# A change to a kernel

A Trainium2 kernel in raw Bass. Each change is traced through the code before it is run; then its result is given, and at the end why.

## The inputs

From the reference program:

~~~python
D_MODEL = 1024
BATCH = 1
SEQ = 2048
DEPTH = 2
DEC_BATCH = 8
DEC_SEQ = 1
PAST_LEN = 4096
PAGE_SIZE = 128
HEAD_DIM = 64
GROUP_W = D_MODEL // 4
CONV_W = GROUP_W
CONV_K = 3
RWKV_W = GROUP_W
RWKV_HEADS = RWKV_W // HEAD_DIM
LORA_W = 64
LORA_A = 64
RWKV_SHIFT_W = 3 * RWKV_W + LORA_W + LORA_A
MLA_HEADS = GROUP_W // HEAD_DIM
Q_RANK = 256
KV_RANK = 128
NOPE_DIM = 64
ROPE_DIM = 32
V_DIM = HEAD_DIM
MLA_W = MLA_HEADS * V_DIM
N_MEM = 256
MEM_HEADS = 4
MEM_W = MEM_HEADS * HEAD_DIM
D_MIX = CONV_W + RWKV_W + MLA_W + MEM_W
IN_SPLITS = (CONV_W, CONV_W, CONV_W, CONV_W, RWKV_SHIFT_W, RWKV_W, Q_RANK, KV_RANK, ROPE_DIM, MLA_W, MEM_W, MEM_W)
D_IN = 4 * CONV_W + RWKV_SHIFT_W + RWKV_W + Q_RANK + KV_RANK + ROPE_DIM + MLA_W + 2 * MEM_W
RWKV_SPLITS = (RWKV_W, RWKV_W, RWKV_W, LORA_W, LORA_A)
Q_BLOCK = 128
RMS_EPS = 1e-6
LNX_EPS = 64e-5
ROPE_BASE = 10000.0
DECAY_SCALE = 0.6065306597
MLA_SCALE = (NOPE_DIM + ROPE_DIM) ** -0.5
NEG_INF = -1e30
~~~

The reference program's inputs, by name, type and shape:

~~~text
x_prompt: float32 [1, 2048, 1024]
x_sample: float32 [8, 1, 1024]
cache_ckv: float32 [2, 320, 128, 128]
cache_krope: float32 [2, 320, 128, 32]
cache_mem_k: float32 [2, 8, 256, 4, 64]
cache_mem_v: float32 [2, 8, 256, 4, 64]
state_conv: float32 [2, 8, 2, 256]
state_rwkv_shift: float32 [2, 8, 896]
state_rwkv: float32 [2, 8, 4, 64, 64]
page_table: int32 [8, 32]
mem_prompt: float32 [1, 256, 1024]
pre_norm_g: float32 [2, 1024]
post_norm_g: float32 [2, 1024]
w_in: float32 [2, 1024, 3360]
w_out: float32 [2, 1024, 1024]
conv_w: float32 [2, 3, 256]
rwkv_mu: float32 [2, 896]
rwkv_w0: float32 [2, 256]
rwkv_w2: float32 [2, 64, 256]
rwkv_a0: float32 [2, 256]
rwkv_a2: float32 [2, 64, 256]
rwkv_k_k: float32 [2, 256]
rwkv_k_a: float32 [2, 256]
rwkv_r_k: float32 [2, 4, 64]
rwkv_lnx_g: float32 [2, 256]
rwkv_lnx_b: float32 [2, 256]
mla_q_norm_g: float32 [2, 256]
mla_w_uq: float32 [2, 256, 384]
mla_kv_norm_g: float32 [2, 128]
mla_w_uk: float32 [2, 128, 4, 64]
mla_w_uv: float32 [2, 128, 4, 64]
mem_norm_g: float32 [2, 1024]
w_mem_k: float32 [2, 1024, 256]
w_mem_v: float32 [2, 1024, 256]
~~~

## The kernel

This version passes the check below. Parts that the changes do not touch are left out, as marked.

~~~python
from contextlib import ExitStack
import concourse.bass as bass
import numpy as np
from concourse import mybir
F32 = mybir.dt.float32
BF16 = mybir.dt.bfloat16
I32 = mybir.dt.int32
ALU = mybir.AluOpType
ACT = mybir.ActivationFunctionType
AX = mybir.AxisListType.X
MULT, ADD, SUB, POW, MAX, MIN = ALU.mult, ALU.add, ALU.subtract, ALU.pow, ALU.max, ALU.min
P = 128
# ... lines 13 to 15 left out
S = 2048
NS = 8
T = 256
# ... lines 19 to 34 left out
GROUPS = [("wlal", 1792, 128), ("k", 1280, 256), ("r", 1024, 256), ("v", 1536, 256), ("ckv", 2432, 192),
          ("qd", 2176, 256), ("mq", 2848, 256), ("cx", 512, 256), ("cc", 256, 256), ("cb", 0, 256),
          ("cg", 768, 256), ("rg", 1920, 256), ("ag", 2592, 256), ("mg", 3104, 256)]
NG = len(GROUPS)
TILES = [(g, i, 128 * i, min(128, w - 128 * i)) for g, (_, _, w) in enumerate(GROUPS) for i in range((w + 127) // 128)]
NTILES = len(TILES)
BY_ACT = {"wlal", "k", "r", "v", "ckv", "qd", "mq", "cx"}
# ... lines 42 to 52 left out
CONSTS = [("ident", 128), ("bones", 128), ("ones", 128), ("mgram", 192), ("m1t", 64), ("mlev", 6 * 64),
# ... lines 54 to 66 left out
def constants():
# ... lines 68 to 72 left out
    put("ident", (r == q) * 1.0)
    put("bones", (r // 64 == q // 64) * 1.0)
    put("ones", np.ones((P, P)))
# ... lines 76 to 94 left out
class Block:
    def __init__(self, l, block, m=None, e=None):
# ... lines 97 to 106 left out
        self.steps = 0
# ... lines 108 to 111 left out
    def at(self, it, k):
        return it * self.n + (k + self.base)
def build_program(nc, a):
    ctx = ExitStack()
    with ctx:
# ... lines 117 to 129 left out
        sproj = sb("sproj", [P, NTILES, NS])
        mix = sb("mix", [P, 8, T])
        pr = sb("pr", [P, 7, T + 1])
        halo = sb("halo", [P, 7])
        qd = sb("qd", [P, 2, T])
# ... lines 135 to 155 left out
        Ls = sb("Ls", [P, 2, T]); eP = sb("eP", [P, 2, T]); Bp = sb("Bp", [P, 2, T]); Kt = sb("Kt", [P, 2, T])
        bon = sb("bon", [P, 2, T])
        T3 = sb("T3", [P, 2, T])
# ... lines 159 to 178 left out
        PP = [ctx.enter_context(nc.psum_tensor(f"bank{i}", [P, 512], F32)) for i in range(8)]
# ... lines 180 to 183 left out
        flat3 = lambda t: t[:, :, :].rearrange("p a t -> p (a t)")
        flat4 = lambda t: t[:, :, :, :].rearrange("p a b t -> p (a b t)")
        An = [flat3(OO)[:, i * 256:(i + 1) * 256].rearrange("p (h t) -> p h t", h=NH) for i in (0, 1)]
        Om = [flat3(OO)[:, i * 256:(i + 1) * 256].rearrange("p (h t) -> p h t", h=NH) for i in (2, 3)]
        sqn = mix[:, 5:8, :]
# ... lines 189 to 195 left out
        nats = [nat, flat3(T12)[:, 0:768].rearrange("p (a k t) -> p a k t", a=2, k=3)]
        eN, eK = (OO[:, 4 * i:4 * i + 4, :].rearrange("p a t -> p (a t)").rearrange("p (i t) -> p i t", i=2) for i in range(2))
        OT = XX[:, :, :, :].rearrange("p h a t -> p h (a t)")
        ckvN = qd[:, 0, :].rearrange("p (t r) -> p t r", r=R)
# ... lines 200 to 202 left out
        inv64 = T3[:, :, :].rearrange("p a (b d) -> p (a b) d", d=64)
        whole = lambda t: t[:, :, :].rearrange("p a (b q) -> p a b q", b=2)
        PTe = [[whole(t) for t in (T1, T2, T3, eP)],
               [pr[:, 2 * i:2 * i + 2, 1:1 + T].rearrange("p a (b q) -> p a b q", b=2) for i in range(3)] + [whole(Ls)]]
        junk = mix[:, :, :].rearrange("p k t -> p (k t)")
# ... lines 208 to 218 left out
        kTs = [PT[:, 0, :, :].rearrange("p i t -> p (i t)"), PT[:, 1, :, :].rearrange("p i t -> p (i t)"),
               Bp[:, :, :].rearrange("p a t -> p (a t)"), Kt[:, :, :].rearrange("p a t -> p (a t)")]
# ... lines 221 to 244 left out
        T1f, T2f, T3f = (t[:, :, :].rearrange("p a t -> p (a t)") for t in (T1, T2, T3))
# ... lines 246 to 250 left out
        def mx(B):
            return mix if B.prompt else smix
        ident, bones, ones = K("ident"), K("bones"), K("ones")
# ... lines 254 to 284 left out
        s_pj = sig("projected", NTILES, base=1)
        s_pa = sig("projection_read", NTILES)
# ... lines 287 to 300 left out
        s_sq = sig("squares_ready", 3)
        s_sqd = sig("squares_summed", 3)
# ... lines 303 to 335 left out
        s_yr = sig("rwkv_out_read", 4)
# ... lines 337 to 379 left out
        s_dml = sig("decode_memory_loaded", 32)
        s_dm1 = sig("decode_partition_max", 1)
        s_dmt = sig("decode_max_turned", 1)
        s_dmd = sig("decode_max_diagonal", 1)
        s_dmb = sig("decode_max_spread", 1)
        s_dm2 = sig("decode_shifts_ready", 1)
        s_dxe = sig("decode_exponentials", 1)
        s_dv = sig("decode_values_done", 1)
        s_dvc = sig("decode_values_copied", 1)
        s_dvt = sig("decode_values_joined", 1)
        xres, csd = a["xres"], a["cs"]
        blk = ctx.enter_context(nc.Block())
        def prompt_loop(eng, body, l):
            for m in range(NB // 2):
                for e in range(2):
                    body(Block(l, m * 2 + e, m, e), m, e)
        def chunk_of(c, m):
            row, x = c // (m + 1), c % (m + 1)
            return row, x - 1 if x else m, row // 4, row // 2 % 2, row % 2
        def chunk_width(B, c, m):
            _, kc, _, j, _ = chunk_of(c, m)
            return min(KC, (2 * B.block + j + 1) * P - kc * KC)
# ... lines 402 to 410 stand in the diff
            return (steps_before(B.l, B.m, B.e) + (B.m + 1) * 8) // 2
        @blk.sync
        def _(sp):
            for s in begun:
                sp.sem_inc(s.h, 1)
            sp.dma_start(cst[:, :], a["cst"]).then_inc(s_const.h, 16)
            sp.dma_start(fmask[:, :], a["fm"]).then_inc(s_const.h, 16)
            sp.wait_ge(s_const.h, 32)
            for l in range(L):
                sl = bass.ds(l, 1)
                count = [0]
                def put(dst, src):
                    sp.dma_start(dst, src).then_inc(s_lw.h, 16)
                    count[0] += 16
                sp.wait_ge(s_pj.h, s_pj.at(l * NB, 0))
                sp.dma_start(memx, a["mem_prompt"][0].rearrange("(t p) d -> p t d", p=P)).then_inc(s_mtl.h, 16)
                def rows(name, src):
                    n = dict(VECS)[name]
                    sp.dma_start(vecrow[VOFF[name]:VOFF[name] + n, :], src.rearrange("a (n p) -> (a n) p", p=P)).then_inc(s_lvl.h, 16)
                sp.wait_ge(s_vr.h, s_vr.at(l, 0))
                rows("pre", a["pre_norm_g"][sl, :])
                rows("conv", a["conv_w"][sl].rearrange("a k c -> a (k c)"))
# ... lines 433 to 585 left out
        def _(pe):
            def mm(out, lhsT, rhs, start=True, stop=True):
                return pe.matmul(out, lhsT, rhs, start=start, stop=stop, skip_group_check=True)
            def tr(out, in_, w):
                return pe.transpose(out, in_, ident[0:w, 0:w])
            def transpose_rows(sig_in, sig_out, it, tiles, w, k):
                for j in range(tiles):
                    pe.wait_ge(sig_in.h, sig_in.at(it, j + 1))
                    for dt in range(KD):
                        c = (dt % 2) * T + j * P
                        last = tr(PP[dt // 2][:, c:c + w], xn[0:w, dt * P:(dt + 1) * P], w)
                    last.then_inc(sig_out.h, k)
            def turn_x(px, j, k=1, bank=6):
# ... lines 599 to 601 left out
                for dt in range(KD):
                    last = tr(PP[bank + dt // 4][:, (dt % 4) * P:(dt % 4 + 1) * P], xn[:, dt * P:(dt + 1) * P], P)
# ... lines 604 to 606 left out
            def tile(B, t, k0=0, k1=KD):
                g, i, c, f = TILES[t]
                bank = tile_bank(t)
                if k0 == 0:
                    if i == 0:
                        pe.wait_ge(s_wi[g % 2].h, s_wi[g % 2].at(B.ip, loads_of_slot(g)))
                    if f == 64:
                        pe.wait_ge(s_kc.h, s_kc.at(B.ip, 1))
                    if 4 <= t < 15:
                        pe.wait_ge(s_pa.h, s_pa.at(B.ip, t - 3))
                    elif t == 15:
                        pe.wait_ge(s_rw.h, s_rw.at(B.it, 1))
                    elif t in (19, 20):
                        pe.wait_ge(s_krt.h, s_krt.at(B.ip, t - 18))
                    elif t == 25:
                        pe.wait_ge(s_ar[1].h, pairs_done(B))
                    elif t == 26:
                        pe.wait_ge(s_pa.h, s_pa.at(B.ip, t))
                    elif t > 16:
                        pe.wait_ge(s_pa.h, s_pa.at(B.ip, t - 1))
                if f == 64:
                    for k in range(KD):
                        for j in range(2):
                            n = P + j * B.ns
                            last = mm(PP[bank][64 * j:64 * j + 64, 0:n], win[:, g % 2, k, c:c + 64], hT[:, k, j * P:j * P + n], k == 0, k == KD - 1)
                    last.then_inc(s_pj.h, 1)
                    return
                for k in range(k0, k1):
                    last = mm(PP[bank][0:f, 0:T + B.ns], win[:, g % 2, k, c:c + f], hT[:, k, 0:T + B.ns], k == 0, k == KD - 1)
                if k1 == KD:
                    last.then_inc(s_pj.h, 1)
# ... lines 638 to 650 left out
            def rest(B, n):
                for s in range(B.steps, B.steps + n):
                    if s < 16:
                        tile(B, 17 + s // 8, s % 8, s % 8 + 1)
                    elif s < 24:
                        h, t = (s - 16) // 2, s % 2
                        if s % 4 == 0:
                            pe.wait_ge(s_qn.h, s_qn.at(B.it, 1))
                            pe.wait_ge(s_pa.h, s_pa.at(B.ip, 18 + h // 2))
                        q = mm(PP[6 + h // 2][:, (h % 2) * T:(h % 2 + 1) * T], wuq[:, t, h, :], qd[:, t, :], t == 0, t == 1)
                        if s % 4 == 3:
                            q.then_inc(s_qp.h, 1)
                    elif s < 28:
                        h = s - 24
                        if h == 0:
                            pe.wait_ge(s_qpr.h, s_qpr.at(B.it, 1))
                        q = mm(PP[6][64 * (h % 2):64 * (h % 2) + 64, (h // 2) * T:(h // 2 + 1) * T], wukn[:, h * NOPE:(h + 1) * NOPE], ckr[:, :])
                        if h == 3:
                            q.then_inc(s_ql.h, 1)
                    elif s < 32:
                        j = (s - 28) // 2
                        if s == 28:
                            pe.wait_ge(s_qpr.h, s_qpr.at(B.it, 2))
                            pe.wait_ge(s_krr.h, s_krr.at(B.it, 1))
                        if s % 2 == 0:
                            tr(PP[7][:, j * P:(j + 1) * P], ckr[:, j * P:(j + 1) * P], P)
                        else:
                            q = tr(PP[7][:, T + j * RD:T + (j + 1) * RD], krr[:, j * P:(j + 1) * P], RD)
                        if s == 31:
                            q.then_inc(s_kr.h, 1)
                    elif s < 34:
                        if s == 32:
                            pe.wait_ge(s_qla.h, s_qla.at(B.it, 1))
                        q = mm(PP[6][:, (s - 32) * T:(s - 31) * T], ckr[:, (s - 32) * P:(s - 31) * P], wuv[:, :])
                        if s == 33:
                            q.then_inc(s_kr.h, 1)
                    else:
                        tile(B, 19 + (s - 34) // 8, (s - 34) % 8, (s - 34) % 8 + 1)
                B.steps += n
            def lora(B):
                pe.wait_ge(s_of.h, s_of.at(B.ot, 0))
                pe.wait_ge(s_th.h, s_th.at(B.it, 1))
                for r0, bank in ((0, 4), (64, 5)):
                    for p in range(2):
                        last = mm(halves(bank, B.n)[:, p, :], w2a2[r0:r0 + 64, p * P:(p + 1) * P],
                                  pr[r0:r0 + 64, 6, 1:1 + B.n])
                last.then_inc(s_lo.h, 1)
            def key_norms(B):
                pe.wait_ge(s_sq.h, s_sq.at(B.it, 1))
                mm(halves(6, B.n), bones, T2[:, :, 0:B.n]).then_inc(s_sqd.h, 1)
# ... lines 701 to 708 stand in the diff
            def rwkv_chunks(B):
                ip = B.ip
                pe.wait_ge(s_pa.h, s_pa.at(ip, 15))
                bonus(B)
                pe.wait_ge(s_rt.h, s_rt.at(B.it, 1))
                def natural(j):
                    if j:
                        pe.wait_ge(s_ntr.h, s_ntr.at(ip, 2))
                        pe.wait_ge(s_anr.h, s_anr.at(ip, 1))
                    for p in range(2):
                        for i, src in enumerate((pr[:, 4 + p, 1 + j * P:1 + (j + 1) * P], Kt[:, p, j * P:(j + 1) * P],
                                                 Bp[:, p, j * P:(j + 1) * P])):
                            tr(PP[4 + p][:, i * P:(i + 1) * P], src, P)
                    for p in range(2):
                        for c in range(2):
                            for h in range(2):
                                o = 3 * P + p * 64
                                last = mm(PP[4 + h][half(c), o:o + 64], KR[half(h), p, j, 0, half(c)], Bp[half(h), p, tok(j, c)])
                    last.then_inc(s_nt.h, 1)
                def half(i):
                    return slice(64 * i, 64 * i + 64)
                def crossed(q, c):
# ... lines 731 to 733 left out
                def grams(j):
                    for p in range(2):
                        for col, src in ((0, Bp), (P, Kt)):
# ... lines 737 to 781 left out
                rest(B, 4)
                pe.wait_ge(s_bor.h, s_bor.at(B.it, 1))
                grams(1)
                rest(B, 4)
                natural(1)
                rest(B, 12)
                for lev in range(5):
                    first_product(lev, 0)
                    first_product(lev, 1)
                    rest(B, 3)
# ... lines 792 to 795 left out
                    rest(B, 3)
                for j in range(2):
                    for c in range(2):
# ... lines 799 to 808 left out
                        if j:
                            pe.wait_ge(s_yr.h, s_yr.at(ip, c + 1))
                        for p in range(2):
                            for h in range(2):
                                mm(PP[4 + c][half(h), p * 64:(p + 1) * 64], BD[half(h), p, :], KR[half(h), p, j, 1, half(c)], p == 0, False)
                        if n == 0:
                            pe.wait_ge(s_xxr.h, s_xxr.at(ip, 10))
                        for p in range(2):
                            for h in range(2):
                                mm(PP[2][half(h), p * 64:(p + 1) * 64], nats[j][half(c), p, 1, half(h)], nats[j][half(c), p, 0, half(h)], p == 0, False)
                        rest(B, 2)
                        pe.wait_ge(s_x0r.h, s_x0r.at(ip, n + 1))
                        for p in range(2):
                            for h in range(2):
                                last = mm(PP[0][half(c), p * P + 64 * h:p * P + 64 * h + 64], XI[j][half(c), 0, 2 * p + h, :], X0[half(c), p, half(h)])
                        last.then_inc(s_sa.h, 1)
                        rest(B, 2)
                        pe.wait_ge(s_sar.h, s_sar.at(ip, n + 1))
                        for p in range(2):
                            for h in range(2):
                                last = mm(PP[2][half(h), p * 64:(p + 1) * 64], nats[j][half(c), p, 2, half(h)], SA[half(c), p, half(h)], False, True)
                        last.then_inc(s_su.h, 1)
                        for p in range(2):
                            for h in range(2):
                                o = PP[4 + c][half(h), p * 64:(p + 1) * 64]
                                mm(o, nats[j][half(c), p, 0, half(h)], gram[j][half(c), 2 * p + h, 2, :], False, False)
# ... lines 835 to 841 stand in the diff
                    _, kc, p, j, h = chunk_of(c, m)
                    w = chunk_width(B, c, m)
                    mm(PP[score_bank(c)][:, 0:w], Q96[:, 2 * p + h, j * P:(j + 1) * P],
                       keysT[:, 2 * p + h, kc * KC:kc * KC + w]).then_inc(s_as.h, 1)
                def turn(c):
# ... lines 847 to 852 stand in the diff
                def values(x):
                    c = (2 * (x // (m + 1)) + 1) * (m + 1) + x % (m + 1)
                    _, kc, p, j, _ = chunk_of(c, m)
                    pe.wait_ge(s_ar[0].h, n0 // 2 + x + 1)
                    pe.wait_ge(s_ar[1].h, n0 // 2 + x + 1)
                    even, odd = PTe[(2 * p + j) % 2][x % (m + 1)], PTo[x % 4]
                    k = chunk_width(B, c, m) // P
                    o = slice((2 * p + j) * P, (2 * p + j + 1) * P)
                    for i in range(k):
                        first, final = x % (m + 1) == 0 and i == 0, x % (m + 1) == m and i == k - 1
                        v = vals[:, kc * 4 + i, 2 * p * HD:(2 * p + 2) * HD]
                        mm(PP[4][0:HD, o], v[:, 0:HD], even[:, i // 2, i % 2, :], first, final)
                        last = mm(PP[4][HD:P, o], v[:, HD:P], odd[:, i, :], first, final)
# ... lines 866 to 875 stand in the diff
                        scores(c + 5)
                    if c >= m + 2 and (c - m) % 2 == 0:
                        values((c - m) // 2 - 1)
                for x in range((n - m - 1) // 2, n // 2):
                    values(x)
            def attention_out(B):
                if B.prompt:
                    memory_scores(B, 0)
                    memory_scores(B, 1)
                    group_norm(B, 0)
# ... lines 886 to 892 stand in the diff
                    return
                pe.wait_ge(s_otr.h, s_otr.at(B.l, 1))
                for h in range(NH):
                    last = mm(PP[4 + h // 2][64 * (h % 2):64 * (h % 2) + 64, 0:B.n], wuv[:, 64 * h:64 * h + 64], sOT[:, h, 0:B.n])
                last.then_inc(s_uv.h, 1)
            def memory_scores(B, j):
                J = slice(j * P, (j + 1) * P)
                for h in range(2):
                    q = slice(64 * h, 64 * h + 64)
                    for p in range(2):
                        last = mm(PP[6 * j + h][:, p * NM:(p + 1) * NM], mq[q, p, J], memKT[q, p, :])
                last.then_inc(s_ms.h, 1)
            def memory(B):
                def turn(j):
                    pe.wait_ge(s_mn.h, s_mn.at(B.ip, j + 1))
                    b0 = 6 * j
                    for q in range(4):
                        for t in range(2):
                            last = tr(PP[b0 + q // 2][:, (q % 2) * T + t * P:(q % 2) * T + (t + 1) * P],
                                      Pm[j][:, q, t * P:(t + 1) * P], P)
                    last.then_inc(s_mt.h, 1)
                def values(j):
# ... lines 915 to 928 left out
            def group_norm(B, part):
                if part == 0:
                    pe.wait_ge(s_yr.h, s_yr.at(B.ip, 4))
# ... lines 932 to 962 left out
            def prompt_states(l):
                tr(PP[0][0:7, 0:P], halo[:, :], P)
                for p in range(2):
                    tr(PP[0][0:2, P + p * P:P + (p + 1) * P], u[:, p, 0:2], P)
                    last = tr(PP[1][0:HD, p * P:(p + 1) * P], BD[:, p, :], P)
                last.then_inc(s_fp.h, 1)
            def sample_step(B, i0):
# ... lines 970 to 972 left out
                if B.block == 0:
                    if i0 == 1:
                        pe.wait_ge(s_sdv.h, s_sdv.at(l, SDV["squares"]))
                        mm(PP[0][:, 0:NS], ones, ssq[:, 0, :])
                        mm(PP[0][:, NS:2 * NS], ones, ssq[:, 1, :], True, False)
                        mm(PP[0][:, NS:2 * NS], ones, ssq[:, 2, :], False, True).then_inc(s_spe.h, 1)
                    elif i0 == 3:
# ... lines 980 to 983 left out
                        tr(PP[1][0:NS, P:2 * P], sck[:, :], P)
                        tr(PP[1][0:NS, 2 * P:2 * P + RD], skrr, RD).then_inc(s_spe.h, 1)
# ... lines 986 to 990 left out
                    elif i0 == 7:
                        pe.wait_ge(s_sdv.h, s_sdv.at(l, SDV["own"]))
                        mm(PP[1][:, 0:32], K("rep", m=RD), qr2[:, :, 0:NS])
                        mm(PP[1][:, 64:96], ones, sown, True, False)
                        mm(PP[1][:, 64:96], ones[0:RD, :], sownr, False, True).then_inc(s_spe.h, 1)
# ... lines 996 to 1016 left out
                elif B.block == 4:
# ... lines 1018 to 1022 left out
                    elif i0 == 5:
                        pe.wait_ge(s_sdv.h, s_sdv.at(l, SDV["variance"]))
                        pe.wait_ge(s_hT.h, s_hT.at(B.px + 1, 2))
                        for i in range(7):
                            tr(PP[i // 4][0:NS, (i % 4) * P:(i % 4 + 1) * P], raw[:, i, :], P)
                        for p in range(2):
                            last = tr(PP[2][0:NS, p * P:(p + 1) * P], su[:, p, :], P)
                        last.then_inc(s_spe.h, 1)
            def decode(n, slot):
                b = n % NS
                def keys(g, order):
# ... lines 1034 to 1041 left out
                    for i in range(4):
                        last = tr(PP[4 + g % 2][:, i * P:(i + 1) * P], pieces[g // 2][:, (4 * (g % 2) + i) * P:(4 * (g % 2) + i + 1) * P], P)
                    last.then_inc(s_dt.h, 1)
                def rotary(half):
# ... lines 1046 to 1050 left out
                    for i in range(4):
                        last = tr(PP[6][:, i * P:(i + 1) * P], krg[:, (4 * half + i) * P:(4 * half + i + 1) * P], P)
# ... lines 1053 to 1062 left out
                def values():
                    pe.wait_ge(s_dxe.h, s_dxe.at(n, 1))
                    pe.wait_ge(s_dml.h, s_dml.at(n, 32))
                    mm(PP[7][:, 384:396], ones, sd[:, 52:64])
# ... lines 1067 to 1081 left out
                elif slot == 3:
                    rotary(0)
                    pe.wait_ge(s_qe.h, s_qe.at(n, 1))
                    mm(PP[7][:, 0:256], ones, flat3(X0)).then_inc(s_qb.h, 1)
# ... lines 1086 to 1096 left out
                elif slot == 7:
                    pe.wait_ge(s_dsr.h, s_dsr.at(n, 1))
                    for half in range(2):
                        last = tr(PP[6][:, half * P:(half + 1) * P], dS[:, half * P:(half + 1) * P], P)
                    last.then_inc(s_dst.h, 1)
                elif slot == 8:
                    pe.wait_ge(s_dm1.h, s_dm1.at(n, 1))
                    tr(PP[7][0:8, 384:512], sd[:, 0:8], P).then_inc(s_dmt.h, 1)
                elif slot == 9:
                    pe.wait_ge(s_dmd.h, s_dmd.at(n, 1))
                    mm(PP[7][:, 400:408], ones[0:8, :], dmx[:, 0:8]).then_inc(s_dmb.h, 1)
# ... lines 1108 to 1113 left out
            for l in range(L):
                pe.wait_ge(s_lvl.h, s_lvl.at(l, s_lvl.n))
                mm(PP[7][:, 0:NVEC], vecrow[:, :], ident[0:NVEC, 0:NVEC]).then_inc(s_vt.h, 1)
# ... lines 1117 to 1127 left out
                for p in range(2):
                    for j in range(2):
                        last = tr(PP[1][:, p * T + j * P:p * T + (j + 1) * P], T1[:, j, p * P:(p + 1) * P], P)
                last.then_inc(s_mem["kt"].h, 1)
                pe.wait_ge(s_lw.h, s_lw.at(l, s_lw.n))
                mm(PP[0][:, 0:NS], shn[:, 0:P], ident[0:NS, 0:NS])
                for i in range(1, 7):
                    tr(PP[0][:, i * NS:(i + 1) * NS], shn[:, i * P:(i + 1) * P], NS)
                for p in range(2):
                    tr(PP[0][:, 64 + 16 * p:80 + 16 * p], cvn[:, p * P:(p + 1) * P], 16)
                for h in range(NH):
                    last = tr(PP[2][0:64, h * P:(h + 1) * P], wukn[:, h * 64:(h + 1) * 64], P)
# ... lines 1140 to 1160 left out
        def _(v):
            def drain():
                v.drain()
# ... lines 1164 to 1183 left out
            def seen_tiles(B, k):
                v.wait_ge(s_pa.h, s_pa.at(B.ip, k))
            def shift(B, a0, a1, seen):
# ... lines 1187 to 1189 left out
                d = T3[:, 0:a1 - a0, 0:n]
# ... lines 1191 to 1198 left out
            def rwkv_prepare(B):
                it, n = B.it, B.n
                kx, rx, vx = (pr[:, i:i + 2, 1:1 + n] for i in (2, 0, 4))
                t1, t2, t3, s_, a_ = (t[:, :, 0:n] for t in (T1, T2, T3, sw, aa))
                shift(B, 6, 7, 1)
                if B.block:
                    decode_operands(B.unit)
                shift(B, 2, 4, 3)
                v.tensor_tensor(t1, kx, scalars(V("kk", 0, 2), n), MULT)
                drain()
                v.tensor_tensor(t2, t1, t1, MULT).then_inc(s_sq.h, 1)
                shift(B, 0, 2, 5)
                if B.block:
                    decode_memory_scores(B.unit)
                shift(B, 4, 6, 7)
                if B.block:
                    decode_max(B.unit)
                    decode_shift(B.unit)
                v.wait_ge(s_lor.h, s_lor.at(it, 1))
                v.tensor_scalar(s_, s_, 0.5, 0.5, MULT, ADD)
                v.tensor_scalar(a_, a_, 0.5, 0.5, MULT, ADD)
                drain()
                for p in range(2):
                    v.tensor_tensor_scan(Ls[:, p, :], K("scan"), sw[:, p, :], 0.0, MULT, ADD)
                drain()
                v.tensor_tensor(T3[:, :, :], Ls[:, :, :], sw[:, :, :], SUB).then_inc(s_sg.h, 1)
                if B.block:
# ... lines 1226 to 1232 stand in the diff
                v.wait_ge(s_sqd.h, s_sqd.at(B.it, 2))
                v.tensor_scalar(sqn[:, 0, 0:n], PP[7][:, 0:n], 1.0 / R, EPS, MULT, ADD)
                v.tensor_scalar(sqn[:, 1, 0:n], PP[7][:, T:T + n], 1.0 / 256, EPS, MULT, ADD).then_inc(s_rw.h, 1)
                v.wait_ge(s_rd.h, s_rd.at(it, 1))
                v.tensor_tensor(t1, t1, t2, MULT)
                drain()
                for p in range(2):
                    v.tensor_scalar(T2[:, p, 0:n], aa[:, p, 0:n], -1.0, V("ka", p), ADD, MULT)
                drain()
                v.scalar_tensor_tensor(kx, t2, 1.0, kx, ADD, MULT)
                drain()
                v.tensor_tensor(t2, rx, kx, MULT)
                drain()
                v.tensor_tensor(t2, t2, scalars(V("rk", 0, 2), n), MULT).then_inc(s_sq.h, 1)
                b_ = Bp[:, :, 0:n]
                v.tensor_tensor(b_, t1, a_, MULT)
                v.wait_ge(s_dec.h, s_dec.at(it, 1))
                drain()
                v.tensor_tensor(b_, b_, eN[:, :, :], MULT)
                v.tensor_tensor(Kt[:, :, :], kx, eN[:, :, :], MULT)
                tt = lambda t: t.rearrange("p a (j t) -> p a j t", j=2)
                v.tensor_tensor(KR[:, :, :, 0, :], tt(T1[:, :, :]), tt(eK[:, :, :]), MULT)
                v.tensor_tensor(KR[:, :, :, 1, :], tt(rx), tt(eP[:, :, :]), MULT).then_inc(s_rt.h, 1)
                drain()
            def latents(B):
                n = B.n
                v.scalar_tensor_tensor(ckr[:, 0:n], ckr[:, 0:n], V("kn"), sqn[:, 0, 0:n], MULT, MULT)
                for t in range(2):
                    last = v.scalar_tensor_tensor(qd[:, t, 0:n], qd[:, t, 0:n], V("qn", t), sqn[:, 1, 0:n], MULT, MULT)
                last.then_inc(s_qn.h, 1)
                drain()
            def bonus(B):
                n = B.n
                v.wait_ge(s_sqd.h, s_sqd.at(B.it, 3))
                v.tensor_tensor(bon[:, :, 0:n], halves(3, n), pr[:, 4:6, 1:1 + n], MULT).then_inc(s_bor.h, 1)
            def convolve(n, taps, halves=(0, 1)):
                for p in halves:
                    v.tensor_scalar(T3[:, p, 0:n], taps[p][0], V("conv", p), None, MULT)
                    drain()
                    v.scalar_tensor_tensor(T3[:, p, 0:n], taps[p][1], V("conv", 2 + p), T3[:, p, 0:n], MULT, ADD)
                    drain()
                    v.scalar_tensor_tensor(T3[:, p, 0:n], u[:, p, 2:2 + n], V("conv", 4 + p), T3[:, p, 0:n], MULT, ADD)
# ... lines 1275 to 1288 left out
            def convolution(B, part):
# ... lines 1290 to 1294 left out
                v.tensor_tensor(mix[:, 0:2, :], mix[:, 0:2, :], T3[:, :, :], MULT)
# ... lines 1296 to 1298 left out
                v.scalar_tensor_tensor(mix[:, 0:2, :], mix[:, 0:2, :], 0.5, sw[:, :, :], MULT, MULT)
            def gate(B, i, g):
                x = mix[:, 2 + 2 * i:4 + 2 * i, :]
                v.wait_ge(s_ge.h, s_ge.at(B.ip, i + 2))
                v.scalar_tensor_tensor(x, g[:, :, :], 1.0, x, ADD, MULT)
# ... lines 1304 to 1310 left out
            def rwkv_chunks(B):
# ... lines 1312 to 1359 left out
                for j in range(2):
                    for c in range(2):
# ... lines 1362 to 1372 left out
                        elif n == 3:
                            gate(B, 0, Ls)
# ... lines 1375 to 1407 left out
            def attention(B, l, m, e):
# ... lines 1409 to 1435 left out
                v.tensor_copy(inv64, scalars(rinv, 64)).then_inc(s_on.h, 1)
            def gate_attention(B):
                n = B.n
                v.wait_ge(s_uv.h, s_uv.at(B.ot, 1))
                if B.prompt:
                    x = mix[:, 4:6, :]
# ... lines 1442 to 1454 left out
            def memory_norm(B, j):
                _, _, total, inv = mst[j]
                v.wait_ge(s_me.h, s_me.at(B.ip, j + 1))
                v.reciprocal(inv, total)
                drain()
                v.tensor_tensor(Pm[j], Pm[j], scalars(inv, T), MULT).then_inc(s_mn.h, 1)
            def memory_out(B):
                v.wait_ge(s_mo.h, s_mo.at(B.ip, 1))
                v.scalar_tensor_tensor(mix[:, 6:8, :], mix[:, 6:8, :], 0.5, halves(2, T), MULT, MULT).then_inc(s_mix.h, 1)
# ... lines 1464 to 1484 left out
            def sample_latents(B):
                l, n = B.l, NS
                v.wait_ge(s_pa.h, s_pa.at(B.ip, NTILES))
# ... lines 1488 to 1582 left out
            def sample_states(l, steps):
                if steps[0] == 0:
                    v.wait_ge(s_sac.h, s_sac.at(l, SAC["decay"]))
                    v.wait_ge(s_sl.h, s_sl.at(l, s_sl.n))
                for i in steps:
# ... lines 1588 to 1613 left out
                if steps[-1] == 4:
# ... lines 1615 to 1637 left out
            def decode_operands(n):
                b = n % NS
                v.tensor_copy(QLd, ql[:, :, b].unsqueeze(1).broadcast_to([P, 4, NH]))
                v.tensor_tensor(X0[:, :, :], smq[:, :, b:b + 1].broadcast_to([P, 2, P]), ident.unsqueeze(1).broadcast_to([P, 2, P]), MULT)\
                    .then_inc(s_qe.h, 1)
            def decode_memory_scores(n):
                v.wait_ge(s_dml.h, s_dml.at(n, 32))
                v.wait_ge(s_qbr.h, s_qbr.at(n, 1))
                v.tensor_tensor(dmt, dmk[:, :, :], flat3(SA).unsqueeze(1).broadcast_to([P, 2, 256]), MULT)
# ... lines 1647 to 1657 left out
            def decode_shift(n):
# ... lines 1659 to 1662 left out
                v.tensor_scalar(dmx[:, 0:8], ident[0:8, 0:8], dmx[:, 8:9], None, MULT).then_inc(s_dmd.h, 1)
# ... lines 1664 to 1702 left out
            for l in range(L):
# ... lines 1704 to 1709 left out
                normalise_rows(s_mem["ss"], s_mem["xn"], s_mem["tp"], s_mem["pw"], s_mem["pr"], l, 2, P, 1)
                take_h(s_mem["tp"], s_mem["hT"], l, "mn", T)
                v.wait_ge(s_mem["kv"].h, s_mem["kv"].at(l, 2))
                for j in range(2):
                    v.tensor_copy(T1[:, j, :], PP[4 + j][:, 0:256])
                    last = v.tensor_copy(memV[:, j, :], PP[4 + j][:, 256:512])
                last.then_inc(s_mem["kvr"].h, 1)
                v.wait_ge(s_mem["kt"].h, s_mem["kt"].at(l, 1))
                v.tensor_copy(memKT[:, :, :], PP[1][:, :].rearrange("p (a m) -> p a m", a=2))
                v.wait_ge(s_wt.h, s_wt.at(l, 1))
                v.tensor_copy(wuq[:, :, :, 96:112], wuq[:, :, :, 80:96])
                v.tensor_copy(wuq[:, :, :, 112:128], wuq[:, :, :, 64:80])
                v.tensor_copy(wukT[:, :, :], PP[2][0:64, :].rearrange("p (h r) -> p h r", h=NH))
                v.tensor_copy(shs[:, :, :], PP[0][:, 0:56].rearrange("p (a b) -> p a b", a=7))
                v.tensor_copy(cvs[:, :, :, :], PP[0][:, 64:96].rearrange("p (a b k) -> p a b k", a=2, b=NS)).then_inc(s_wr.h, 1)
                v.wait_ge(s_mem["out"].h, s_mem["out"].at(l, 64))
                v.tensor_copy(st[:, 47:48], st[:, 46:47])
                drain()
                def block(B, m, e):
                    rwkv_prepare(B)
                    rwkv_chunks(B)
                    attention(B, l, m, e)
# ... lines 1732 to 1739 stand in the diff
                    gate(B, 2, Bp)
                    drain()
                    memory_out(B)
                    rwkv_finish(B)
                    if B.block == 0:
                        sample_latents(B)
                    elif B.block == 1:
                        sample_prepare(B)
                    elif B.block == 2:
                        sample_states(l, (0, 1, 2))
                    elif B.block == 3:
                        sample_states(l, (3, 4))
                    elif B.block == 4:
                        sample_finish(l)
                    if B.block < 5:
                        drain()
                        v.tensor_copy(st[:, 47:48], st[:, 46:47]).then_inc(s_sbk.h, 1)
                    residual(B)
                prompt_loop(lambda: v, block, l)
                B, n = Block(l, None), l * NS + NS - 1
                v.wait_ge(s_fp.h, s_fp.at(l, 1))
                v.tensor_copy(fst[0:7, 0:P], PP[0][0:7, 0:P])
# ... lines 1762 to 1774 left out
        def _(act):
# ... lines 1776 to 1782 left out
            for l in range(L):
# ... lines 1784 to 1794 left out
                def sum_squares(px, tiles=2, out=flat3(OO)):
# ... lines 1796 to 1814 left out
                def take_tile(B, t, o):
                    f = TILES[t][3]
                    bank = tile_bank(t)
                    act.wait_ge(s_pj.h, s_pj.at(B.ip, t + 1))
                    if f == 64:
                        if B.ns:
                            act.activation(sproj[0:f, t, :], PP[bank][f:P, P:P + NS], ACT.Copy)
                        for j in range(2):
                            J = slice(j * P, (j + 1) * P)
                            act.activation(krp[:, J], PP[bank][f * j + RD:f * j + 2 * RD, 0:P], ACT.Copy)
                            last = act.activation(o[:, J], PP[bank][f * j:f * j + RD, 0:P], ACT.Copy)
                        last.then_inc(s_pa.h, 1)
                        return
                    if B.ns:
                        act.activation(sproj[0:f, t, :], PP[bank][0:f, T:T + NS], ACT.Copy)
                    act.activation(o, PP[bank][0:o.shape[0], 0:T], ACT.Copy).then_inc(s_pa.h, 1)
                def begin(B):
                    it, n, w = B.it, B.n, min(B.n, P)
                    dst = {"wlal": pr[:, 6:7], "k": pr[:, 2:4], "r": pr[:, 0:2], "v": pr[:, 4:6], "qd": qd,
                           "mq": mq, "cx": cxs}
                    def take(name):
                        for t, (g, i, c, f) in enumerate(TILES):
# ... lines 1837 to 1844 left out
                            take_tile(B, t, o)
# ... lines 1846 to 1867 left out
                    take("qd")
# ... lines 1869 to 1871 left out
                    act.activation(eK[:, :, :], T3[:, :, :], ACT.Exp, scale=-DECAY).then_inc(s_dec.h, 1)
# ... lines 1873 to 1875 left out
                    act.activation(sqn[:, 0:2, :], sqn[:, 0:2, :], ACT.Ln)
                    act.drain()
                    act.activation(T2[:, :, :], T2[:, :, :], ACT.Exp, scale=-0.5)
                    act.activation(sqn[:, 0:2, :], sqn[:, 0:2, :], ACT.Exp, scale=-0.5).then_inc(s_rd.h, 1)
                    take("cx")
                def decode(n, t):
# ... lines 1882 to 1893 left out
                    elif t == 3:
                        rotary(0, 5)
                        act.wait_ge(s_qb.h, s_qb.at(n, 1))
                        act.activation(flat3(SA), PP[7][:, 0:256], ACT.Copy).then_inc(s_qbr.h, 1)
# ... lines 1898 to 1937 left out
                def block(B, m, e):
                    ip = B.ip
                    begin(B)
                    take_tile(B, 15, u[:, 0, 2:2 + T])
                    take_tile(B, 16, u[:, 1, 2:2 + T])
# ... lines 1943 to 1960 left out
                    def rwkv_out(n):
# ... lines 1962 to 1964 left out
                        act.activation(yy[:, :, n * 64:(n + 1) * 64], PP[4 + n % 2][:, 0:P].rearrange("p (a t) -> p a t", a=2), ACT.Copy).then_inc(s_yr.h, 1)
                    def gate(x, g):
                        act.drain()
                        act.activation(g[:, :, :], x, ACT.Tanh, scale=0.5).then_inc(s_ge.h, 1)
                    natural(0)
                    take_tile(B, 17, mix[:, 0, :])
                    natural(1)
                    take_tile(B, 18, mix[:, 1, :])
# ... lines 1973 to 1986 left out
                    act.activation(kro[:, :, :], PP[7][:, T:T + 2 * RD].rearrange("p (a t) -> p a t", a=2), ACT.Copy).then_inc(s_krt.h, 1)
                    act.wait_ge(s_krt.h, s_krt.at(ip, 1))
                    for out, src in ((a["ckv"], ckvN), (a["krope"], kro[:, :, :])):
                        act.dma_start(out[sl, bass.ds(B.tok, T), :].rearrange("a (t p) c -> p (a t) c", p=P), src).then_inc(s_co.h, 16)
                    level(2)
                    act.wait_ge(s_kr.h, s_kr.at(B.it, 2))
                    act.activation(vals[:, bass.ds(B.block * 2, 2), :], PP[6][:, :].rearrange("p (a t) -> p a t", a=2), ACT.Copy).then_inc(s_krt.h, 1)
                    level(3)
                    take_tile(B, 19, aa[:, 0, :])
                    level(4)
                    take_tile(B, 20, aa[:, 1, :])
                    gate(aa[:, :, :], sw)
                    if B.turns:
                        sum_squares(B.px + 1)
                    rwkv_out(0)
                    take_tile(B, 21, mix[:, 2, :])
                    rwkv_out(1)
                    take_tile(B, 22, mix[:, 3, :])
                    gate(mix[:, 2:4, :], Ls)
                    rwkv_out(2)
                    if B.turns:
                        act.wait_ge(s_sur.h, s_sur.at(ip, 2))
# ... lines 2009 to 2016 stand in the diff
                        w = chunk_width(B, c, m)
                        act.wait_ge(s_an.h, s_an.at(ip, row + 1))
                        if c >= 2:
                            act.wait_ge(s_at.h, n0 + c - 1 + s_at.base)
                        act.activation(Sm[:, c % 2, 0:w], PP[score_bank(c)][:, 0:w], ACT.Exp, bias=rneg[:, row:row + 1],
                                       scale=MLA_SCALE, accum_out=psum[:, row, kc:kc + 1]).then_inc(s_ae.h, 1)
                    def take(c):
                        _, kc, p, j, h = chunk_of(c, m)
                        x, k = copies_of(c, m), chunk_width(B, c, m) // P
                        act.wait_ge(s_at.h, n0 + c + 1 + s_at.base)
                        if h:
                            if x >= 4:
                                act.wait_ge(s_av.h, n0 // 2 + x - 3 + s_av.base)
                            act.activation(PTo[x % 4][:, 0:k, :], PP[2 + c % 2][:, 0:k * P].rearrange("p (a t) -> p a t", a=k), ACT.Copy)\
                                .then_inc(s_ar[1].h, 1)
                            return
                        if 2 * p + j >= 2:
                            act.wait_ge(s_av.h, n0 // 2 + x - 2 * (m + 1) + 1 + s_av.base)
                        o, q = PTe[(2 * p + j) % 2][x % (m + 1)], PP[2 + c % 2][:, 0:k * P].rearrange("p (a t) -> p a t", t=P)
                        if k == 1:
                            last = act.activation(o[:, 0, 0, :], PP[2 + c % 2][:, 0:P], ACT.Copy)
                        elif k == 3:
                            act.activation(o[:, 0, :, :], q[:, 0:2, :], ACT.Copy)
                            last = act.activation(o[:, 1, 0, :], q[:, 2, :], ACT.Copy)
                        else:
                            last = act.activation(o[:, 0:k // 2, :, :], q.rearrange("p (a b) t -> p a b t", b=2), ACT.Copy)
                        last.then_inc(s_ar[0].h, 1)
                    n = 8 * (m + 1)
                    probs(0)
# ... lines 2046 to 2052 stand in the diff
                            last = act.activation(Pm[j][:, q, :], PP[6 * j + q // 2][:, (q % 2) * T:(q % 2) * T + T], ACT.Exp,
                                                  bias=mst[j][1][:, q:q + 1], scale=MEM_SCALE, accum_out=mst[j][2][:, q:q + 1])
                        last.then_inc(s_me.h, 1)
                        take_tile(B, 25 + j, mix[:, 6 + j, :])
                    for j in range(2):
                        act.wait_ge(s_mt.h, s_mt.at(ip, j + 1))
                        for q in range(2):
                            last = act.activation(PTm[j][:, q, :, :], PP[6 * j + q][:, :].rearrange("p (a t) -> p a t", a=4), ACT.Copy)
                        last.then_inc(s_mtr.h, 1)
                    gate(mix[:, 6:8, :], Bp)
                    variance_root(B)
                    if B.turns:
                        take_h(B.px + 1, 0, tile_cols(0), bank=0)
                        normalise(B.px + 1, 1)
                        take_h(B.px + 1, 1, tile_cols(1), bank=2)
                    if B.block == 0:
                        sample_queries()
                    elif B.block == 1:
                        sample_gates()
                    finish(B)
                def sample_queries():
                    act.wait_ge(s_spe.h, s_spe.at(l, SPE["queries"]))
# ... lines 2075 to 2208 left out
~~~

## The check

Each version is built for the chip and then run in the instruction-level simulator with its race detector on. The run must end, and the outputs must be finite and agree with the reference within bounds. A version can fail by a data race, a semaphore race, a deadlock, NaN or inf, wrong values, a read of memory that it has not written, or a refusal by the build. The simulator fills memory that was never written with NaN and refuses most reads of bytes that still belong to an earlier tile. The race detector takes semaphore waits and drains, with what follows from them, as order. Queue order serves between TensorE's matmuls and transposes, except in the row-tile case below; on another engine it does not order a compute instruction's write after an earlier compute instruction's read, whatever the distance. It also counts as data races, when nothing orders them, two engines on one PSUM bank and 32-partition quadrant, reads included; two matmuls from different row tiles of one tiling mode into one bank and quadrant; and two Pool instructions in which different Q7 cores both read or both write the same 16 partitions, the cores being counted from each operand's start partition. A wait on an engine's compute instruction covers its earlier compute instructions. Most reads of SBUF or PSUM bytes last written under another tensor's name are refused, padding included.

## Change 1, to the kernel above

~~~diff
--- before.py
+++ after.py
@@ -402,9 +402,9 @@
         def copies_of(c, m):
             return c // (m + 1) // 2 * (m + 1) + c % (m + 1)
         def score_bank(c):
-            return (0, 1, 6, 7, 5)[c % 5]
+            return (0, 1, 7, 6, 5)[c % 5]
         def tile_bank(t):
-            return t % 4 if t < 15 else 6 + (t - 15 + (t > 18)) % 2 if t < 25 else 3
+            return t % 4 if t < 15 else 6 + (t - 15 + (t > 18)) % 2 if t < 24 else 3
         def steps_before(l, m, e):
             return l * STEPS + (m + e) * (m + 1) * 8
         def pairs_done(B):
@@ -701,8 +701,7 @@
             def latent_norms(B):
                 pe.wait_ge(s_sq.h, s_sq.at(B.it, 2))
                 mm(PP[7][:, 0:B.n], ones, sqn[:, 0, 0:B.n])
-                mm(PP[7][:, T:T + B.n], ones, sqn[:, 1, 0:B.n], True, False)
-                mm(PP[7][:, T:T + B.n], ones, sqn[:, 2, 0:B.n], False, True).then_inc(s_sqd.h, 1)
+                mm(PP[7][:, T:T + B.n], ones, sqn[:, 1, 0:B.n]).then_inc(s_sqd.h, 1)
             def bonus(B):
                 pe.wait_ge(s_sq.h, s_sq.at(B.it, 3))
                 mm(halves(3, B.n), bones, T2[:, :, 0:B.n]).then_inc(s_sqd.h, 1)
@@ -835,7 +834,7 @@
                                 last = mm(o, SA[half(c), p, half(h)], gram[j][half(c), 2 * p + h, 0, :], False, True)
                         last.then_inc(s_y.h, 1)
                         rest(B, 2)
-                rest(B, 82 - B.steps)
+                rest(B, 74 - B.steps)
             def attention(B, l, m, e):
                 n0, n = steps_before(l, m, e), 8 * (m + 1)
                 def scores(c):
@@ -847,6 +846,8 @@
                     pe.wait_ge(s_ae.h, n0 + c + 1)
                     if c >= 2:
                         pe.wait_ge(s_ar[chunk_of(c - 2, m)[4]].h, n0 // 2 + copies_of(c - 2, m) + 1)
+                    if c == 1:
+                        pe.wait_ge(s_pa.h, s_pa.at(B.ip, NTILES - 2))
                     for i in range(chunk_width(B, c, m) // P):
                         last = tr(PP[2 + c % 2][:, i * P:(i + 1) * P], Sm[:, c % 2, i * P:(i + 1) * P], P)
                     last.then_inc(s_at.h, 1)
@@ -866,10 +867,13 @@
                     last.then_inc(s_av.h, 1)
                 pe.wait_ge(s_kvd.h, s_kvd.at(B.it, 1))
                 pe.wait_ge(s_krt.h, s_krt.at(B.ip, 2))
-                pe.wait_ge(s_pa.h, s_pa.at(B.ip, NTILES - 2))
-                pe.wait_ge(s_yr.h, s_yr.at(B.ip, 4))
                 for c in range(5):
+                    if c == 2:
+                        pe.wait_ge(s_pa.h, s_pa.at(B.ip, NTILES - 3))
+                    elif c == 4:
+                        pe.wait_ge(s_yr.h, s_yr.at(B.ip, 4))
                     scores(c)
+                tile(B, 24)
                 for c in range(n):
                     turn(c)
                     if c + 5 < n:
@@ -886,7 +890,7 @@
                     tile(B, 25)
                     pe.wait_ge(s_on.h, s_on.at(B.ip, 1))
                     for i in range(4):
-                        last = mm(PP[5][:, i * P:(i + 1) * P], inv64[:, 2 * i:2 * i + 2, :], ident)
+                        last = tr(PP[5][:, i * P:(i + 1) * P], flat3(T3)[:, i * P:(i + 1) * P], P)
                     last.then_inc(s_uv.h, 1)
                     group_norm(B, 1)
                     tile(B, 26)
@@ -1226,7 +1230,9 @@
                     decode_finish(B.unit)
                 seen_tiles(B, 11)
                 v.tensor_tensor(sqn[:, 0, 0:n], ckr[:, 0:n], ckr[:, 0:n], MULT)
-                v.tensor_tensor(sqn[:, 1:3, 0:n], qd[:, :, 0:n], qd[:, :, 0:n], MULT).then_inc(s_sq.h, 1)
+                v.tensor_tensor(sqn[:, 1:3, 0:n], qd[:, :, 0:n], qd[:, :, 0:n], MULT)
+                drain()
+                v.tensor_tensor(sqn[:, 1, 0:n], sqn[:, 1, 0:n], sqn[:, 2, 0:n], ADD).then_inc(s_sq.h, 1)
                 rotate_keys(B)
                 v.wait_ge(s_sqd.h, s_sqd.at(it, 1))
                 v.tensor_scalar(t2, halves(6, n), 1e-12, None, ADD)
@@ -1732,8 +1738,8 @@
                     memory_max(B, 0)
                     memory_max(B, 1)
                     centre(B)
+                    memory_norm(B, 0)
                     gate(B, 1, Kt)
-                    memory_norm(B, 0)
                     gate_attention(B)
                     memory_norm(B, 1)
                     variance(B)
@@ -2009,8 +2015,6 @@
                         normalise(B.px + 1, 0)
                     rwkv_out(3)
                     take_tile(B, 23, mix[:, 4, :])
-                    take_tile(B, 24, mix[:, 5, :])
-                    gate(mix[:, 4:6, :], Kt)
                     n0 = steps_before(l, m, e)
                     def probs(c):
                         row, kc, _, _, _ = chunk_of(c, m)
@@ -2046,7 +2050,10 @@
                     for c in range(n):
                         if c + 1 < n:
                             probs(c + 1)
+                        if c == 0:
+                            take_tile(B, 24, mix[:, 5, :])
                         take(c)
+                    gate(mix[:, 4:6, :], Kt)
                     for j in range(2):
                         act.wait_ge(s_mx.h, s_mx.at(ip, j + 1))
                         for q in range(4):
~~~

### Trace

1. Hunks in order.
 - `score_bank`: slots 2 and 3 swap from banks 6, 7 to 7, 6. `tile_bank`: tile 24 moves from bank 6 to bank 3.
 - `latent_norms`: the two accumulating matmuls on `sqn[:,1]`, `sqn[:,2]` become one on `sqn[:,1]`.
 - The PE chunk loop's final `rest` target goes from 82 to 74.
 - `turn(1)` gains a wait on `s_pa` 25.
 - The waits before the scores become `s_pa` 24 at c=2 and `s_yr` 4 at c=4. `tile(B, 24)` is issued after the five scores.
 - The bank 5 matmuls against `ident` become transposes of `flat3(T3)`.
 - `rwkv_prepare` adds a drain and an in-place ADD into `sqn[:,1]`.
 - Vector `block`: `memory_norm(B, 0)` now precedes `gate(B, 1, Kt)`.
 - ScalarE: `take_tile(24)` moves to c==0 of the attention loop, and `gate(mix[:, 4:6, :], Kt)` moves behind that loop.

2. Banks. Tiles 15 to 23 give 6,7,6,7,7,6,7,6,7, and 24, 25, 26 give bank 3. `scores(2)` writes bank 7, last holding tile 23; `s_pa.at(B.ip, NTILES - 3)` is 24, which `take_tile(23)` supplies. `scores(3)` writes bank 6, whose tile 22 was taken earlier by the same in-order engine. `scores(4)` writes bank 5, read by `rwkv_out(3)`; the `s_yr` 4 wait stands before it, and also before any use of bank 4 by `values`.

3. Do scores 0 and 1 lose a needed wait? They write banks 0 and 1. PE has already waited `s_sar` at n=3 for bank 0, and `s_xxr` 10 for the inversion products. No printed reader of bank 1 remains. `s_kvd` and `s_krt` 2 still precede the operand reads.

4. Tile 24 in bank 3. `tile` waits `s_pa.at(ip, 23)`. Bank 3's bonus read is covered by the `s_bor` wait, and the inversion by `s_xxr` 10, as far as the printed lines show. The next writer, `turn(1)`, waits for `s_pa` 25, exactly tile 24's read. Tile 25 waits for `s_ar[1]` at `pairs_done`, and the last `values` waited for both copy counters.

5. Could this cycle? PE issues scores 0..4, tile 24, then `turn(0)` (`s_ae` 1) and `turn(1)` (`s_ae` 2, `s_pa` 25). ScalarE issues `probs(0)`, `probs(1)`, `take_tile(24)`, then `take(0)` on `s_at`. `probs` 0 and 1 need only maxima over scores; with m=3 a row has 4 chunks and 5 scores are issued ahead. Tile 24 needs nothing from `turn`. No cycle appears.

6. Step count. The printed `rest` calls give 4+4+12 = 20, levels 5*6 = 30 (50), chunks 4*6 = 24 (74). Steps 34..73 cover 19+(0..39)//8, tiles 19 to 23. Tile 24 then runs whole in `attention`. Left-out lines could hold other `rest` calls; the printed sum matches 74. As a cross-check, step 31 falls at the end of level 1 (32 steps), which is where ScalarE needs it before `level(2)`.

7. Latent squares. The drain separates the writes of `sqn[:,1:3]` from the ADD, which reads and writes the same elements. The ADD carries `s_sq`; a wait on it covers the earlier write of `sqn[:,0]`. PE still issues one `s_sqd` increment. Both matmuls in bank 7 now start and stop alone, so neither has a partial sum to lose. The value is the same sum of 256 squares.

8. Transpose. `inv64[:, 2i:2i+2, :]` covers columns 128i..128i+127 of T3, the same as `flat3(T3)[:, i*P:(i+1)*P]`. `lhsT.T @ ident` is the transpose. The types are fp32, all within bank 5, after `s_on`. The values are equal.

9. Gate counter. `s_ge` increments in the order sw, Ls, Kt, Bp; `gate(B, 1, Kt)` waits 3 and ScalarE issues that before the memory exponentials. `memory_norm(0)` waits `s_me` 1, which comes after gate 3. No deadlock. Kt is overwritten later than before, so its PE reads are further away.

10. Neighbours of the moved vector instruction. `gate` writes `mix[:, 4:6, :]` with `v.scalar_tensor_tensor(x, g[:, :, :], 1.0, x, ADD, MULT)`. `gate_attention` takes `x = mix[:, 4:6, :]`. In the old order `memory_norm(B, 0)` stood between them, and its `drain()` between `v.reciprocal(inv, total)` and the `Pm` product separated the write from the read. In the new order that drain runs before the gate.

11. Does something else order them? `gate_attention` begins with `v.wait_ge(s_uv.h, s_uv.at(B.ot, 1))`. PE increments `s_uv` after waiting `s_on`, which the vector engine raised at the end of `attention`, before the gate. The printed PE steps before it (memory scores, `group_norm` 0, tile 25) wait for nothing after the gate; `s_mn` 1 comes from `memory_norm(0)`, now also before the gate. So the wait can pass with the gate's write outstanding. The Trainium skill's VectorE page states that the automatic flush does not make a same-engine read-after-write safe without a semaphore or an intervening op, and a semaphore wait that does not cover the write adds nothing.

12. Could `gate` end in a drain? The lines after its printed body are left out, as are those in `gate_attention` after `x`. The block itself writes `gate(B, 2, Bp)`, `drain()`, `memory_out(B)`, where the latter reads `mix[:, 6:8]`; an explicit drain there suggests `gate` has none. The prompt branch must multiply the gated x by bank 5, and its first operation most likely reads x.

13. Weighing. Banks, counters, transposes and the latent sum hold. The exposed place is the read of `mix[:, 4:6]` in `gate_attention` directly behind the gate's write, once per prompt block on every schedule, with only `s_uv` between them. The forecast is a data race on `mix`; the remaining doubt is a drain in left-out lines.

Verdict before the run: it fails with a data race (chance of passing: 27 in 100).

### Result

The version failed with a data race.

~~~text
RaceCondition: Single-core race (core 0)
READ(mix) without proper synchronization with prior op WRITE(mix) which is DVE instruction #216, but this READ is only synchronized with DVE instructions through #214.
Prior Instruction I-21925 : DVE TensorScalarPtr wait:S[gate_tanh_ready]>=3 out=[dt.float32@mix_set+1024:[[2048, 128], [1, 512]]] in=[dt.float32@Kt_set:[[512, 128], [1, 512]], 1, dt.float32@mix_set+1024:[[2048, 128], [1, 512]]] op0=AluOpType.add reverse0=False op1=AluOpType.mult reverse1=False apply_transpose=False is_tensor_scalar_addr=False is_scalar_tensor_tensor=True is_tensor_tensor_scan=False negate_second_output=False 
Current Instruction I-21927 : DVE TensorScalarPtr wait:S[attention_projected]>=1 out=[dt.float32@mix_set+1024:[[2048, 128], [1, 512]]] in=[dt.float32@mix_set+1024:[[2048, 128], [1, 512]], 0.5, dt.float32@bank4_set:[[512, 128], [1, 512]]] op0=AluOpType.mult reverse0=False op1=AluOpType.mult reverse1=False apply_transpose=False is_tensor_scalar_addr=False is_scalar_tensor_tensor=True is_tensor_tensor_scan=False negate_second_output=False 
~~~

## Trying a fix

Steps 10 and 11 found it: the prior WRITE(mix), DVE #216, is `gate(B, 1, Kt)`, waiting `gate_tanh_ready` 3; the READ is `gate_attention`, waiting `attention_projected` 1, synchronized only through #214. A `drain()` between them supplies the order and keeps the change's new sequence.

~~~diff
--- before.py
+++ after.py
@@ -1741,4 +1741,5 @@
                     memory_norm(B, 0)
                     gate(B, 1, Kt)
+                    drain()
                     gate_attention(B)
                     memory_norm(B, 1)
~~~

The drain stands after the write of `mix[:, 4:6, :]` and before the in-place product of `gate_attention`, so both its read and its write are ordered behind the gate. It changes no semaphore count and waits on no other engine, so it adds no cycle. The other moved gate pairs keep their drains. What remains is a fault that this race hid, in later blocks or left-out lines around tile 24 and bank 3. Chance of passing: 86 in 100.

The patched version passed the check.

The run confirms that the added `drain()` closes the race; the patched version was not run on a chip. It cures the fault and keeps every hunk. In the forecast, "The other moved gate pairs keep their drains" is wrong: of the Vector engine's gates, the change alters the order around only `gate(B, 1, Kt)`. `gate(B, 2, Bp)` was not moved, and its drain is printed.

## Why change 1 failed

The check's rule decides the case: on the Vector engine, a read after a write needs a drain or a wait that covers the write. Before the change, the `drain()` inside `memory_norm(B, 0)` followed the gate and gave that order. The Trainium skill's VectorE page agrees; its measured stale cases are a `[P,1]` statistic and a tile's tail. This read streams the whole region in write order, so harm on a chip is unclear.

The trace in hindsight. The forecast of a data race on `mix` was right, by the right cause; steps 10 and 11 decided it. The product with bank 5 that step 12 names is not printed; the racing read multiplies `mix` by 0.5 and bank 4. Step 12 also guessed that the gate has no trailing drain and that the first operation reads x; the message bears out both. Steps 3, 4 and 6 leaned on left-out lines. The recounts hold: 27 tiles, 20 + 30 + 24 = 74 steps. The patched version keeps every hunk of the change, so together they pass the check with the drain added; none was tested alone.

To carry over. When calls on an engine other than TensorE are reordered, check whether a moved one held the only drain or covering wait between a write and a later read of a buffer, or between a read and a later write. Then trace any wait in front of the later access back to see whether its signal can be raised before the earlier access has finished.
